# Split of the MoE experts between full and half-size blocks, and the block positions of the overflow path

A Trainium2 kernel in Tile, reviewed for correctness before it was run.

## The reference

~~~python
import math
import jax, jax.numpy as jnp
from jax import lax
import numpy as np
D_MODEL = 1024
BATCH = 1
SEQ = 512
DEPTH = 2
N_MIXERS = 2
N_LAYERS_A = (DEPTH + 1) // 2
N_LAYERS_B = DEPTH // 2
A_HEADS = 4
A_QK_DIM = D_MODEL // (2 * A_HEADS)
A_V_DIM = D_MODEL // A_HEADS
A_CHUNK = 128
A_HQ = A_HEADS * A_QK_DIM
A_HV = A_HEADS * A_V_DIM
A_IN_COLS = 2 * A_HQ + 2 * A_HV + 2 * A_HEADS
B_HEADS = 8
B_HEAD_DIM = D_MODEL // (2 * B_HEADS)
B_V_DIM = 2 * B_HEAD_DIM
B_ROT_DIM = B_HEAD_DIM // 4
ROPE_THETA = 500000.0
Q_BLOCK = 128
B_IN_COLS = 3 * D_MODEL
N_EXPERTS = 16
N_GROUPS = 4
EXPERTS_PER_GROUP = N_EXPERTS // N_GROUPS
TOP_K = 2
D_EXPERT = 512
MOE_BLOCK = 128
EPS = 1e-6
kernel_name = "hybrid_mlstm_diffattn_grouped_moe"
def _rms(x, g):
    xf = x.astype(jnp.float32)
    y = xf * lax.rsqrt(jnp.mean(xf * xf, axis=-1, keepdims=True) + EPS)
    return y * g.astype(jnp.float32)
def _chunks(t):
    b_, h_, s_ = t.shape[:3]
    t = t.reshape(b_, h_, s_ // A_CHUNK, A_CHUNK, *t.shape[3:])
    return jnp.moveaxis(t, 2, 0)
def _mlstm_chunkwise(q, k, v, i_pre, log_f):
    b_, h_, s_, dk = q.shape
    dv = v.shape[-1]
    causal = jnp.tril(jnp.ones((A_CHUNK, A_CHUNK), dtype=bool))
    def step(carry, inp):
        C, n, m = carry
        qc, kc, vc, ic, fc = inp
        b = jnp.cumsum(fc, axis=-1)
        log_d = b[..., :, None] - b[..., None, :] + ic[..., None, :]
        log_d = jnp.where(causal, log_d, -jnp.inf)
        log_inter = b + m[..., None]
        m_t = jnp.maximum(jnp.max(log_d, axis=-1), log_inter)
        d = jnp.exp(log_d - m_t[..., None])
        inter = jnp.exp(log_inter - m_t)
        s = jnp.einsum('bhtd,bhsd->bhts', qc, kc) * d
        num = jnp.einsum('bhts,bhsv->bhtv', s, vc) + inter[..., None] * jnp.einsum('bhtd,bhdv->bhtv', qc, C)
        den = jnp.sum(s, axis=-1) + inter * jnp.einsum('bhtd,bhd->bht', qc, n)
        h = num / jnp.maximum(jnp.abs(den), jnp.exp(-m_t))[..., None]
        b_last = b[..., -1]
        log_w = b_last[..., None] - b + ic
        m_new = jnp.maximum(b_last + m, jnp.max(log_w, axis=-1))
        w = jnp.exp(log_w - m_new[..., None])
        decay = jnp.exp(b_last + m - m_new)
        kw = kc * w[..., None]
        C_new = decay[..., None, None] * C + jnp.einsum('bhsd,bhsv->bhdv', kw, vc)
        n_new = decay[..., None] * n + jnp.sum(kw, axis=2)
        return (C_new, n_new, m_new), h
    init = (jnp.zeros((b_, h_, dk, dv), jnp.float32), jnp.zeros((b_, h_, dk), jnp.float32),
            jnp.zeros((b_, h_), jnp.float32))
    _, hs = lax.scan(step, init, (_chunks(q), _chunks(k), _chunks(v), _chunks(i_pre), _chunks(log_f)))
    return jnp.moveaxis(hs, 0, 2).reshape(b_, h_, s_, dv)
def _mlstm_mixer(h, w_in, b_if, h_norm, w_out):
    b_, s_, _ = h.shape
    proj = h @ w_in.astype(h.dtype)
    q = proj[..., :A_HQ].reshape(b_, s_, A_HEADS, A_QK_DIM)
    k = proj[..., A_HQ:2 * A_HQ].reshape(b_, s_, A_HEADS, A_QK_DIM)
    v = proj[..., 2 * A_HQ:2 * A_HQ + A_HV].reshape(b_, s_, A_HEADS, A_V_DIM)
    o = proj[..., 2 * A_HQ + A_HV:2 * A_HQ + 2 * A_HV]
    gates = proj[..., 2 * A_HQ + 2 * A_HV:].astype(jnp.float32) + b_if.astype(jnp.float32)
    i_pre = jnp.transpose(gates[..., :A_HEADS], (0, 2, 1))
    log_f = jax.nn.log_sigmoid(jnp.transpose(gates[..., A_HEADS:], (0, 2, 1)))
    q = jnp.transpose(q, (0, 2, 1, 3)).astype(jnp.float32)
    k = jnp.transpose(k, (0, 2, 1, 3)).astype(jnp.float32) * (A_QK_DIM ** -0.5)
    v = jnp.transpose(v, (0, 2, 1, 3)).astype(jnp.float32)
    hout = _mlstm_chunkwise(q, k, v, i_pre, log_f)
    hout = _rms(jnp.transpose(hout, (0, 2, 1, 3)), h_norm.reshape(A_HEADS, A_V_DIM))
    hout = hout.reshape(b_, s_, A_HV) * jax.nn.sigmoid(o.astype(jnp.float32))
    return hout.astype(h.dtype) @ w_out.astype(h.dtype)
def _partial_rope(t, positions):
    half = B_ROT_DIM // 2
    inv_freq = ROPE_THETA ** (-jnp.arange(0, B_ROT_DIM, 2, dtype=jnp.float32) / B_ROT_DIM)
    ang = positions.astype(jnp.float32)[..., None] * inv_freq
    cos = jnp.cos(ang)[:, :, None, None, :]
    sin = jnp.sin(ang)[:, :, None, None, :]
    x1 = t[..., :half]
    x2 = t[..., half:B_ROT_DIM]
    return jnp.concatenate([x1 * cos - x2 * sin, x2 * cos + x1 * sin, t[..., B_ROT_DIM:]], axis=-1)
def _diff_attention(h, positions, w_in, q_norm, k_norm, lam_q1, lam_k1, lam_q2, lam_k2, o_norm, w_out, layer_idx):
    b_, s_, _ = h.shape
    proj = h @ w_in.astype(h.dtype)
    q = proj[..., :D_MODEL].reshape(b_, s_, B_HEADS, 2, B_HEAD_DIM)
    k = proj[..., D_MODEL:2 * D_MODEL].reshape(b_, s_, B_HEADS, 2, B_HEAD_DIM)
    v = proj[..., 2 * D_MODEL:].reshape(b_, s_, B_HEADS, B_V_DIM).astype(jnp.float32)
    q = _partial_rope(_rms(q, q_norm), positions)
    k = _partial_rope(_rms(k, k_norm), positions)
    q = jnp.transpose(q, (0, 2, 3, 1, 4)) * (B_HEAD_DIM ** -0.5)
    k = jnp.transpose(k, (0, 2, 3, 1, 4))
    v = jnp.transpose(v, (0, 2, 1, 3))
    lam_init = 0.8 - 0.6 * math.exp(-0.3 * layer_idx)
    lam = (jnp.exp(jnp.sum(lam_q1.astype(jnp.float32) * lam_k1.astype(jnp.float32)))
           - jnp.exp(jnp.sum(lam_q2.astype(jnp.float32) * lam_k2.astype(jnp.float32))) + lam_init)
    outs = []
    for j in range(s_ // Q_BLOCK):
        s0 = j * Q_BLOCK
        e = s0 + Q_BLOCK
        sc = jnp.einsum('bhcqd,bhckd->bhcqk', q[:, :, :, s0:e], k[:, :, :, :e])
        mask = (s0 + jnp.arange(Q_BLOCK))[:, None] >= jnp.arange(e)[None, :]
        p = jax.nn.softmax(jnp.where(mask, sc, -jnp.inf), axis=-1)
        a = p[:, :, 0] - lam * p[:, :, 1]
        outs.append(jnp.einsum('bhqk,bhkv->bhqv', a, v[:, :, :e]))
    o = jnp.concatenate(outs, axis=2)
    o = _rms(o, o_norm) * (1.0 - lam_init)
    o = jnp.transpose(o, (0, 2, 1, 3)).reshape(b_, s_, D_MODEL)
    return o.astype(h.dtype) @ w_out.astype(h.dtype)
def _grouped_moe(h, w_router, router_bias, w_gu, w_down):
    b_, s_, d_ = h.shape
    n_tok = b_ * s_
    xt = h.reshape(n_tok, d_)
    scores = jax.nn.sigmoid((xt @ w_router.astype(h.dtype)).astype(jnp.float32))
    biased = (scores + router_bias.astype(jnp.float32)).reshape(n_tok, N_GROUPS, EXPERTS_PER_GROUP)
    grp_score = jnp.sum(lax.top_k(biased, 2)[0], axis=-1)
    g_sel = jnp.argmax(grp_score, axis=-1)
    in_grp = jnp.take_along_axis(biased, g_sel[:, None, None], axis=1)[:, 0]
    _, local_idx = lax.top_k(in_grp, TOP_K)
    expert_idx = g_sel[:, None].astype(jnp.int32) * EXPERTS_PER_GROUP + local_idx.astype(jnp.int32)
    gate_w = jnp.take_along_axis(scores, expert_idx, axis=1)
    gate_w = gate_w / jnp.sum(gate_w, axis=-1, keepdims=True)
    n_assign = n_tok * TOP_K
    n_blocks = (n_assign + N_EXPERTS * (MOE_BLOCK - 1) + MOE_BLOCK - 1) // MOE_BLOCK
    cap = n_blocks * MOE_BLOCK
    flat_e = expert_idx.reshape(n_assign)
    flat_tok = jnp.repeat(jnp.arange(n_tok, dtype=jnp.int32), TOP_K)
    order = jnp.argsort(flat_e, stable=True)
    sorted_e = flat_e[order]
    sorted_tok = flat_tok[order]
    sorted_w = gate_w.reshape(n_assign)[order]
    counts = jnp.bincount(flat_e, length=N_EXPERTS).astype(jnp.int32)
    starts = jnp.cumsum(counts) - counts
    padded = ((counts + MOE_BLOCK - 1) // MOE_BLOCK) * MOE_BLOCK
    pad_ends = jnp.cumsum(padded)
    pad_starts = pad_ends - padded
    dest = pad_starts[sorted_e] + (jnp.arange(n_assign, dtype=jnp.int32) - starts[sorted_e])
    buf_tok = jnp.full((cap,), n_tok, jnp.int32).at[dest].set(sorted_tok)
    x_pad = jnp.concatenate([xt, jnp.zeros((1, d_), xt.dtype)], axis=0)
    xb = x_pad[buf_tok].reshape(n_blocks, MOE_BLOCK, d_)
    block_e = jnp.minimum(jnp.searchsorted(pad_ends, jnp.arange(n_blocks, dtype=jnp.int32) * MOE_BLOCK, side='right'),
                          N_EXPERTS - 1)
    def expert_block(args):
        xblk, e = args
        gu = xblk @ w_gu[e].astype(xblk.dtype)
        act = jax.nn.silu(gu[:, :D_EXPERT]) * gu[:, D_EXPERT:]
        return act @ w_down[e].astype(xblk.dtype)
    yb = lax.map(expert_block, (xb, block_e)).reshape(cap, d_)
    contrib = yb[dest].astype(jnp.float32) * sorted_w[:, None]
    y = jax.ops.segment_sum(contrib, sorted_tok, num_segments=n_tok)
    return y.reshape(b_, s_, d_).astype(h.dtype)
def setup_inputs(seed: int = 0) -> dict:
    key = jax.random.key(seed)
    ks = jax.random.split(key, 24)
    f32 = jnp.float32
    nrm = lambda k, shape, s: jax.random.normal(k, shape, f32) * s
    offs = jax.random.randint(ks[2], (BATCH, 1), 0, 4096, dtype=jnp.int32)
    positions = offs + jnp.arange(SEQ, dtype=jnp.int32)[None, :]
    f_bias = jnp.linspace(3.0, 6.0, A_HEADS, dtype=f32)[None, :] + nrm(ks[8], (N_LAYERS_A, A_HEADS), 0.1)
    i_bias = nrm(ks[9], (N_LAYERS_A, A_HEADS), 0.1)
    return {
        "x": nrm(ks[0], (BATCH, SEQ, D_MODEL), 1.0),
        "c": nrm(ks[1], (BATCH, D_MODEL), 1.0),
        "positions": positions,
        "norm1": 1.0 + nrm(ks[3], (DEPTH, D_MODEL), 0.02),
        "norm2": 1.0 + nrm(ks[4], (DEPTH, D_MODEL), 0.02),
        "w_ada": nrm(ks[5], (DEPTH, D_MODEL, 6 * D_MODEL), 0.5 * D_MODEL ** -0.5),
        "b_ada": nrm(ks[6], (DEPTH, 6 * D_MODEL), 0.02),
        "a_w_in": nrm(ks[7], (N_LAYERS_A, D_MODEL, A_IN_COLS), D_MODEL ** -0.5),
        "a_b_if": jnp.concatenate([i_bias, f_bias], axis=-1),
        "a_h_norm": 1.0 + nrm(ks[10], (N_LAYERS_A, A_HV), 0.02),
        "a_w_out": nrm(ks[11], (N_LAYERS_A, A_HV, D_MODEL), A_HV ** -0.5),
        "b_w_in": nrm(ks[12], (N_LAYERS_B, D_MODEL, B_IN_COLS), D_MODEL ** -0.5),
        "b_q_norm": 1.0 + nrm(ks[13], (N_LAYERS_B, B_HEAD_DIM), 0.02),
        "b_k_norm": 1.0 + nrm(ks[14], (N_LAYERS_B, B_HEAD_DIM), 0.02),
        "b_lam_q1": nrm(ks[15], (N_LAYERS_B, B_HEAD_DIM), 0.1),
        "b_lam_k1": nrm(ks[16], (N_LAYERS_B, B_HEAD_DIM), 0.1),
        "b_lam_q2": nrm(ks[17], (N_LAYERS_B, B_HEAD_DIM), 0.1),
        "b_lam_k2": nrm(ks[18], (N_LAYERS_B, B_HEAD_DIM), 0.1),
        "b_o_norm": 1.0 + nrm(ks[19], (N_LAYERS_B, B_V_DIM), 0.02),
        "b_w_out": nrm(ks[20], (N_LAYERS_B, D_MODEL, D_MODEL), D_MODEL ** -0.5),
        "w_router": nrm(ks[21], (D_MODEL, N_EXPERTS), D_MODEL ** -0.5),
        "router_bias": nrm(ks[22], (N_EXPERTS,), 0.01),
        "moe_w_gu": nrm(ks[23], (DEPTH, N_EXPERTS, D_MODEL, 2 * D_EXPERT), D_MODEL ** -0.5),
        "moe_w_down": nrm(jax.random.fold_in(key, 99), (DEPTH, N_EXPERTS, D_EXPERT, D_MODEL), D_EXPERT ** -0.5),
    }
def reference(x, c, positions, norm1, norm2, w_ada, b_ada, a_w_in, a_b_if, a_h_norm, a_w_out,
              b_w_in, b_q_norm, b_k_norm, b_lam_q1, b_lam_k1, b_lam_q2, b_lam_k2, b_o_norm, b_w_out,
              w_router, router_bias, moe_w_gu, moe_w_down):
    c_act = jax.nn.silu(c.astype(jnp.float32))
    for l in range(DEPTH):
        mod = (c_act @ w_ada[l].astype(jnp.float32) + b_ada[l].astype(jnp.float32))[:, None, :]
        sh1, sc1, g1, sh2, sc2, g2 = jnp.split(mod, 6, axis=-1)
        h = (_rms(x, norm1[l]) * (1.0 + sc1) + sh1).astype(x.dtype)
        j = l // N_MIXERS
        if l % N_MIXERS == 0:
            y = _mlstm_mixer(h, a_w_in[j], a_b_if[j], a_h_norm[j], a_w_out[j])
        else:
            y = _diff_attention(h, positions, b_w_in[j], b_q_norm[j], b_k_norm[j], b_lam_q1[j], b_lam_k1[j],
                                b_lam_q2[j], b_lam_k2[j], b_o_norm[j], b_w_out[j], l)
        x = (x.astype(jnp.float32) + g1 * y.astype(jnp.float32)).astype(x.dtype)
        h = (_rms(x, norm2[l]) * (1.0 + sc2) + sh2).astype(x.dtype)
        y = _grouped_moe(h, w_router, router_bias, moe_w_gu[l], moe_w_down[l])
        x = (x.astype(jnp.float32) + g2 * y.astype(jnp.float32)).astype(x.dtype)
    return x
_drawn_inputs = setup_inputs
def setup_inputs(seed=0):
    import zlib
    import numpy as np
    out = dict(_drawn_inputs(seed))
    spreads = {}
    factors = {'norm1': 2.78,
     'a_h_norm': 3.254,
     'b_q_norm': 8.0,
     'b_k_norm': 8.0,
     'b_lam_q1': 2.977,
     'b_lam_k1': 3.399,
     'b_lam_q2': 3.238,
     'b_lam_k2': 4.015,
     'b_o_norm': 5.079}
    for name, (base, spread) in spreads.items():
        noise = np.random.default_rng([zlib.crc32(name.encode()), seed]).standard_normal(out[name].shape)
        drawn = base * np.exp(spread * noise) if base else spread * noise
        out[name] = __import__('jax').numpy.asarray(drawn.astype(out[name].dtype))
    for name, factor in factors.items():
        out[name] = (out[name] * factor).astype(out[name].dtype)
    return out
~~~

## The kernel before

This version passed the check below.

Parts that the change does not touch are left out, as marked.

~~~python
import math
from contextlib import ExitStack, nullcontext
from itertools import chain, islice
import numpy as np
import concourse.bass as bass
import concourse.tile as tile
from concourse import mybir
from concourse.bass import ds
from concourse._compat import with_exitstack
F32 = mybir.dt.float32
F32R = mybir.dt.float32r
BF16 = mybir.dt.bfloat16
I32 = mybir.dt.int32
AF = mybir.ActivationFunctionType
ALU = mybir.AluOpType
AX = mybir.AxisListType
PSUM = bass.MemoryType.PSUM
DRAM = bass.MemoryType.DRAM
P = 128
S = 512
D = 1024
NT = S // P
NK = D // P
EPS = 1e-6
NEG = -1e30
AH = 4
ADV = 256
AQK = 512
BH = 8
BHD = 64
ROPE_HALF = 8
ROPE_THETA = 500000.0
NE = 16
EPG = 4
DE = 512
OOB = 2048
NS = 3
NBIG = 6
ND = NE - NS
NSM = ND - NBIG
CS = 64
N_RAW = 4
N_RAW2 = 7
N_LO = 2
N_EARLY = 3, 5
N_LAST = 1, 0
MAGIC = 12582912.0
C1 = 6.28125
C2 = float(np.float32(np.round((2 * math.pi - C1) * 2.0 ** 18) * 2.0 ** -18))
C3 = float(np.float32(2 * math.pi - C1 - C2))
@with_exitstack
def trunk(ctx, tc, x, c, positions, norm1, norm2, w_ada, b_ada, a_w_in, a_b_if, a_h_norm, a_w_out,
          b_w_in, b_q_norm, b_k_norm, b_lam_q1, b_lam_k1, b_lam_q2, b_lam_k2, b_o_norm, b_w_out,
          w_router, router_bias, moe_w_gu, moe_w_down, out, upto=99):
    nc = tc.nc
    V, A, T, G, SP = nc.vector, nc.scalar, nc.tensor, nc.gpsimd, nc.sync
    const = ctx.enter_context(tc.tile_pool(name="const", bufs=1))
    raws = ctx.enter_context(tc.tile_pool(name="raws", bufs=N_RAW))
    wsp = ctx.enter_context(tc.tile_pool(name="wsp", bufs=3))
    small = ctx.enter_context(tc.tile_pool(name="small", bufs=2))
    dram = ctx.enter_context(tc.tile_pool(name="dram", bufs=1, space=DRAM))
    ps_mm = ctx.enter_context(tc.tile_pool(name="ps_mm", bufs=4, space=PSUM))
    ps_y = ctx.enter_context(tc.tile_pool(name="ps_y", bufs=2, space=PSUM))
    ps_t = ctx.enter_context(tc.tile_pool(name="ps_t", bufs=2, space=PSUM))
    def mm_tile(name):
        return ps_mm.tile([P, 512], F32, tag="mm", name=name)
    def y_tile(name):
        return ps_y.tile([P, 512], F32, tag="y", name=name)
    def t_tile(name):
        return ps_t.tile([P, 512], F32, tag="t", name=name)
    queue = []
    clock = [0, 0]
    def later(delay, fn):
        clock[1] += 1
        queue.append((clock[0] + delay * 1.5, clock[1], fn))
    def run_first():
        first = min(queue, key=lambda q: q[:2])
        queue.remove(first)
        first[2]()
    def step(most=2):
        clock[0] += 1
        for _ in range(most):
            if queue and min(q[0] for q in queue) <= clock[0]:
                run_first()
    def drain():
        while queue:
            clock[0] = max(clock[0], min(q[0] for q in queue))
            run_first()
    live = {}
    def take(what, most):
        while live.get(what, 0) >= most:
            run_first()
        live[what] = live.get(what, 0) + 1
    def give(what):
        live[what] -= 1
    start = wsp.tile([P, 4, P], F32, tag="whi", name="start")
    crow, vrow, vrow2, jp = start[0:NK, 0], start[:, 1], start[0:16, 2], start[:, 3]
    SP.dma_start(crow, c.rearrange("o (r p) -> (o r) p", p=P))
    xt = []
    for t in range(NT):
        x_t = const.tile([P, D], F32, name=f"x{t}")
        SP.dma_start(x_t, x[0, t * P:(t + 1) * P, :])
        xt.append(x_t)
        if t < 3:
            SP.dma_start((vrow[0:96], vrow[96:112], vrow2)[t],
                         (b_ada, norm1, norm2)[t].rearrange("l (r p) -> (l r) p", p=P))
    def past(dst):
        G.iota(dst, pattern=[[1, P]], base=0, channel_multiplier=-1, allow_small_or_imprecise_dtypes=True)
    ident = const.tile([P, P], F32, name="ident")
    before = const.tile([P, P], BF16, name="before")
    ones_b = const.tile([P, P], BF16, name="ones_b")
    V.memset(ones_b, 1.0)
    ones_f = const.tile([P, P], F32, name="ones_f")
    V.memset(ones_f, 1.0)
    nhalf = const.tile([P, 16], F32, name="nhalf")
    V.memset(nhalf, -0.5)
    past(jp)
    V.tensor_scalar(ident, jp, 0.0, None, op0=ALU.is_equal)
    V.tensor_scalar(before, jp, 0.0, None, op0=ALU.is_gt)
    pc = t_tile("pc")
    T.transpose(pc[:, 0:NK], crow, ident[0:NK, 0:NK])
    cact = const.tile([P, NK], F32, name="cact")
    A.activation(cact, pc[:, 0:NK], AF.Silu)
    pv = t_tile("pv")
    T.transpose(pv[:, 0:112], vrow[0:112, :], ident[0:112, 0:112])
    T.transpose(pv[:, 112:128], vrow2, ident[0:16, 0:16])
    vcol = const.tile([P, P], F32, name="vcol")
    V.tensor_copy(vcol, pv[:, 0:P])
    badc = vcol[:, 0:96].rearrange("p (l j k) -> p l j k", l=2, j=6)
    n1c = vcol[:, 96:112].rearrange("p (l k) -> p l k", l=2)
    n2c = vcol[:, 112:128].rearrange("p (l k) -> p l k", l=2)
    wrt = const.tile([P, NK, NE], F32, name="wrt")
    rbias = const.tile([P, NE], F32, name="rbias")
    eidx = const.tile([P, NE], F32, name="eidx")
    left = const.tile([P, EPG, EPG], F32, name="left")
    jidx = const.tile([P, 16, NE], F32, name="jidx")
    full = const.tile([1, NT, NE], F32, name="full")
    twin = const.tile([CS, P], F32, name="twin")
    hoff = const.tile([P, 1], F32, name="hoff")
    marks = const.tile([P, 2, NT, 2], F32, name="marks")
    gw = const.tile([P, 2, NT], F32, name="gw")
    awr = const.tile([P, NK, NE], F32, name="awr")
    swr = const.tile([P, NE], F32, name="swr")
    slot = const.tile([P, P], F32, name="slot")
    h2ds, yds = [], []
    for l in range(2):
        h2ds.append(dram.tile([S, D], F32, name=f"h2d{l}"))
        yds.append(dram.tile([2 * S, D], F32, name=f"yd{l}"))
# ... lines 149 to 171 left out
    def load(src, a, n, name, where=None, after=None):
        pool, tag, bufs = where or (raws, "raw", N_RAW)
        raw = pool.tile([P, a, n], F32, tag=tag, name=name, bufs=bufs)
# ... lines 175 to 179 left out
    def split(raw, a, n, name, on=V):
        hi = wsp.tile([P, a, n], F32R, tag="whi", name=name + "h")
        lo = wsp.tile([P, a, n], F32R, tag="wlo", name=name + "l", bufs=N_LO)
# ... lines 183 to 193 left out
    mod = const.tile([P, 2, 6, NK], F32, name="mod")
    def ada(l, j):
        if room[2]:
            room[2].pop()()
        acc = room[0].tile([P, D], F32, tag="acc", name=f"acc{l}{j}", bufs=room[1])
# ... lines 199 to 219 left out
    def ada_sums(l, j, acc):
        cs = small.tile([P, 2, 4], F32, tag="cs", name=f"cs{l}{j}", bufs=2)
        column_sums(cs, (acc[:, 0:512], acc[:, 512:]), f"psada{l}{j}")
        V.tensor_tensor(mod[:, l, j], cs.rearrange("p a k -> p (a k)"), badc[:, l, j], op=ALU.add)
    def ada_half(hf, where):
        accs = []
        for i, j in enumerate((1, 0)):
            acc = room[0].tile([P, D], F32, tag="acc", name=f"acc0{j}{hf}", bufs=2)
# ... lines 228 to 240 left out
        def sums():
            cs = small.tile([P, 2, 4], F32, tag="cs", name=f"cs0{hf}", bufs=2)
# ... lines 243 to 249 left out
    def modscale(l, j, nrm, name):
        a = small.tile([P, NK], F32, tag="modscale", name=name, bufs=4)
# ... lines 252 to 260 left out
    def rstd_of(src, ncol, count, name):
        r = small.tile([P, ncol], F32, tag=f"rstd{ncol}", name=name, bufs=4)
# ... lines 263 to 265 left out
    def normed_T(l, t, pool, junk, dst, rows, bank):
        ss = small.tile([P, 1], F32, tag="ss", name=f"ss{l}{t}", bufs=4)
# ... lines 268 to 274 left out
        rrow = pool.tile([P, P], F32, tag="rot", name=f"rrows{l}{t}", bufs=2)
# ... lines 276 to 279 left out
    def operand(pool, shape, name):
        return [[pool.tile(shape, F32R, tag=f"h{c}{i}", name=f"{name}{c}{i}") for i in range(2)] for c in "hl"]
# ... lines 282 to 285 left out
    def scale_of(l, k4):
        a1 = small.tile([P, 4], F32, tag="modscale", name=f"a1_{l}{k4.start}", bufs=4)
# ... lines 288 to 396 left out
    def mlstm(outer, mods):
# ... lines 398 to 400 left out
        with ExitStack() as st:
            soon = st.enter_context(tc.tile_pool(name="soon0", bufs=1))
            pool = st.enter_context(tc.tile_pool(name="mls", bufs=1))
            room[0:2] = soon, 2
            xT = pool.tile([P, NK, S], F32, tag="xnT", name="xnT0")
            rows = [y_tile(f"rrow0{i}") for i in range(2)]
            for t in range(NT):
                normed_T(0, t, pool, pool.tile([P, D], F32, tag="xn", name=f"sq0{t}"), xT[:, :, t * P:(t + 1) * P], rows, mm_tile)
# ... lines 409 to 416 left out
            upto_f = pool.tile([P, P], F32, name="upto_f")
            past(upto_f)
            maskT = pool.tile([P, P], F32, name="maskT")
            V.tensor_scalar(maskT, upto_f, 0.0, NEG, op0=ALU.is_lt, op1=ALU.mult)
            V.tensor_scalar(upto_f, upto_f, 0.0, None, op0=ALU.is_ge)
            wg_raw = pool.tile([P, NK, 2 * AH], F32, name="wg_raw")
            hold(wg_raw[:, 0, 0:1], 0)
            SP.dma_start(wg_raw, wk(w_in[:, 3072:3080]))
            bif = pool.tile([P, 2 * AH], F32, name="bif")
            hn = pool.tile([P, D], F32, name="hn")
            later(12, moe_constants)
            gt = lambda name: pool.tile([P, NT, AH], F32, name=name)
            NCH = NT * AH
            av, wv, ie, dec, enm, nm, b, bl = (gt(n) for n in ("av", "wv", "ie", "dec", "enm", "nm", "b", "bl"))
            as4 = lambda ps, o: ps[:, o:o + NCH].rearrange("p (t h) -> p t h", t=NT)
            def gates_split():
# ... lines 433 to 436 left out
                wg = pool.tile([P, NK, 4 * AH], F32R, name="wg")
# ... lines 438 to 440 left out
            def gates_logits(wg):
# ... lines 442 to 446 left out
                gT = pool.tile([16, S], F32, name="gT")
                A.activation(gT, psg[0:16], AF.Copy)
                later(2, lambda: gates_turn(gT))
            def gates_turn(gT):
# ... lines 451 to 454 left out
                ga = pool.tile([P, NT, 2 * AH], F32, name="ga")
# ... lines 456 to 478 left out
            def gates_rows():
                psa = t_tile("psa")
                T.transpose(psa[0:NCH, 0:P], av.rearrange("p t h -> p (t h)"), ident)
                ar = pool.tile([NCH, P], F32, name="ar")
                cm = pool.tile([NCH, P], F32, name="cm")
# ... lines 484 to 486 left out
            def gates_cols(cm):
# ... lines 488 to 491 left out
                mp = pool.tile([P, NT + 1, AH], F32, name="mp")
# ... lines 493 to 508 left out
            qT = soon.tile([P, AH, S], F32, tag="qT", name="qT")
            kT = soon.tile([P, AH, S], F32, tag="kT", name="kT")
# ... lines 511 to 516 left out
            va = pool.tile([P, NT, AH, ADV + 1], F32, tag="xn", name="va")
            V.memset(va[:, :, :, ADV:ADV + 1], 1.0)
            later(8, lambda: attention_constants(pool))
            hrows = [pool.tile([P, 2, D], F32, tag="h8", name=f"hrow{q}", bufs=2) for q in range(2)]
            hrow = lambda t: hrows[t // 2][:, t % 2]
            core = pool.tile([P, NK, S], F32, tag="xnT", name="core").rearrange("p k s -> p (k s)")
            W = 2 * (ADV + 1)
# ... lines 524 to 528 left out
            def prep(g, i):
# ... lines 530 to 535 left out
                dT = pool.tile([P, 2, P], F32, tag="dT", name=f"dT{g}{i}", bufs=2)
                V.tensor_tensor(dT, ps[:, 0:2 * P].rearrange("p (h t) -> p h t", h=2),
                                maskT[:, None, :].to_broadcast([P, 2, P]), op=ALU.add)
                if i:
                    qis[g, i] = pool.tile([P, 2, P], F32, tag="qi", name=f"qi{g}{i}", bufs=2)
# ... lines 541 to 547 left out
                sTs[g, i] = pool.tile([P, 2, P], F32, tag="sT", name=f"sT{g}{i}", bufs=3)
# ... lines 549 to 558 left out
            def numer(g, i):
# ... lines 560 to 567 left out
                r = pool.tile([P, 2], F32, tag="r2", name=f"r2{g}{i}", bufs=2)
# ... lines 569 to 572 left out
                ss = pool.tile([P, 2], F32, tag="ss2", name=f"ss2{g}{i}", bufs=2)
                for n in range(2):
                    junk = pool.tile([P, ADV], BF16, tag="jk", name=f"jk{i}{n}", bufs=1)
# ... lines 576 to 630 left out
    TURNS = ((0, 4), (4, 2), (6, 2))
    lam_init = 0.8 - 0.6 * math.exp(-0.3)
    R2 = 2 * ROPE_HALF
    def rope_tables(pool):
        pos_i = pool.tile([P, NT], I32, name="pos_i")
        hold(pos_i[:, 0:1])
        SP.dma_start(pos_i, positions[0, :].rearrange("(t p) -> p t", p=P))
        pos = pool.tile([P, NT], F32, name="pos")
        V.tensor_copy(pos, pos_i)
        freq = pool.tile([P, ROPE_HALF], F32, name="freq")
# ... lines 641 to 643 left out
        ang, n, r, q = (pool.tile(shape, F32, name=nm) for nm in ("ang", "nturn", "rem", "quad"))
# ... lines 645 to 658 left out
    def attention_constants(pool):
        sin, cos = rope_tables(pool)
        lamv = pool.tile([P, 4, BHD], F32, name="lamv")
# ... lines 662 to 664 left out
        lam2 = pool.tile([P, 2], F32, name="lam2")
        nlam = const.tile([P, 1], F32, name="nlam")
# ... lines 667 to 672 left out
        onr = const.tile([P, 1], F32, name="onr")
# ... lines 674 to 676 left out
        for nm, w in (("q", b_q_norm), ("k", b_k_norm)):
            wr = pool.tile([P, R2], F32, name=f"wr{nm}")
            hold(wr[:, 0:1])
            SP.dma_start(wr, w[0:1, 0:R2].to_broadcast([P, R2]))
            wc = const.tile([P, 1], F32, name=f"wc{nm}")
# ... lines 682 to 685 left out
            tab = const.tile([P, NT, 2 * R2], F32, name=f"tab{nm}")
# ... lines 687 to 695 left out
    def attention(outer, mods):
# ... lines 697 to 700 left out
        with ExitStack() as st:
            soon = st.enter_context(tc.tile_pool(name="soon1", bufs=1))
            pool = st.enter_context(tc.tile_pool(name="att", bufs=1))
            room[0:2] = soon, 1
            qTs, kTs, vs = ([p.tile([P, n, S], F32, name=f"{nm}{n}") for p, n in ((soon, BH - 2), (pool, 2))]
# ... lines 706 to 709 left out
            maskW = pool.tile([P, S], F32, name="maskW")
# ... lines 711 to 715 left out
            for t in range(NT):
                x = pool.tile([P, NK, P], F32, tag=f"orow{t}", name=f"xnT1{t}")
                normed_T(1, t, pool, soon.tile([P, D], F32, tag="acc", name=f"sq1{t}"), x, rows, mm_tile if t % 2 else t_tile)
                modulated_tokens(x, h, t, a1)
            orow = [pool.tile([P, BH, P], F32, tag=f"orow{j}", name=f"orow{j}") for j in range(NT)]
            oss = pool.tile([P, NT, BH], F32, name="oss")
            turns, turned = [], set()
            pending = {(j, h0): nh for j in range(NT) for h0, nh in TURNS}
            def evac_qk(t, ps, dst, tab, wc, h0, nh):
                ng, n = 2 * nh, nh * P
                take("qrow", 3)
                row = pool.tile([P, 512], F32, tag="qrow", name="qrow", bufs=3)[:, 0:n]
                sq = pool.tile([P, 512], F32, tag="p1", name="qsq", bufs=3)[:, 0:n]
                ss = pool.tile([P, 8], F32, tag="qss", name="qss", bufs=3)[:, 0:ng]
# ... lines 730 to 735 left out
                rot = pool.tile([P, 8, R2], F32, tag="rot", name="rot", bufs=2)[:, 0:ng]
# ... lines 737 to 749 left out
            def scores(j, h):
# ... lines 751 to 754 left out
                mx = pool.tile([P, 6], F32, tag="mx", name=f"mx{j}{h}", bufs=4)
                for cc in range(2):
# ... lines 757 to 760 left out
                    p = pool.tile([P, S], F32, tag=f"p{cc}", name=f"p{j}{h}{cc}", bufs=3)
# ... lines 762 to 773 left out
            def probs_T(j, h, p0, mx):
# ... lines 775 to 780 left out
                aT = pool.tile([P, S], F32, tag="aT", name=f"aTs{j}{h}", bufs=2)
                A.activation(aT[:, 0:n], pt[:, 0:n], AF.Copy)
                later(2, lambda: values(j, h, aT, mx))
            def values(j, h, aT, mx):
# ... lines 785 to 791 left out
                junk = pool.tile([P, P], BF16, tag="ojk", name="ojk")
# ... lines 793 to 806 left out
            def heads_turn(j, h0, nh):
# ... lines 808 to 813 left out
                o32 = pool.tile([P, S], F32, tag="aT", name="o32", bufs=2)[:, 0:n]
# ... lines 815 to 842 left out
    def ranks(pool, dst, v, n):
        shape = [P, n, EPG, EPG]
        other, own = v[:, :, None, :].to_broadcast(shape), v[:, :, :, None].to_broadcast(shape)
        gt, eq = (pool.tile(shape, F32, tag=f"{nm}{n}", name=nm, bufs=1) for nm in ("gt", "eq"))
# ... lines 847 to 851 left out
    def route(l, ahead, pool, h2d):
        a2 = modscale(l, 4, n2c[:, l], f"a2_{l}")
        arow, srow = (pool.tile([P, D], F32, name=n) for n in ("arow", "srow"))
# ... lines 855 to 865 left out
        eid, pk = (ahead.tile([P, 2, NT], F32, name=n) for n in ("eid", "pk"))
        lst = ahead.tile([P, 2, NS], I32, name="lst")
        count = ahead.tile([P, NE], F32, name="count")
        past = ahead.tile([1, 1], I32, name="past")
        exc = ahead.tile([P, NE], F32, name="exc")
        lstd = ahead.tile([P, 2, ND], I32, name="lstd")
        ids = ahead.tile([1, ND], I32, name="ids")
        gates = ahead.tile([P, NS + ND], F32, name="gates")
        rows2 = ahead.tile([P, NSM], I32, name="rows2")
        twins = ahead.tile([P, 3, NSM], F32, name="twins")
        dyn = slice(NS, NE)
        ohb = pool.tile([P, NT, NE], BF16, name="ohb")
        xgs = [ahead.tile([P, D], F32, name=f"xg{i}") for i in range(2)]
        cols = pool.tile([P, 4, NE], F32, name="cols")
        sums = cols[:, 0:2].rearrange("p c e -> p (c e)")
        sg = cols[:, 2]
        byrank = pool.tile([P, 3, ND], F32, name="byrank")
        psr, rst = {}, {}
        g4 = lambda v: v.rearrange("p t (g e) -> p (t g) e", e=EPG)
        def tile_done(t):
            h2 = pool.tile([P, D], F32, name=f"h2{t}") if t < 2 else xgs[t - 2]
            xT = pool.tile([P, NK, P], F32, tag="h2T", name=f"x2T{t}", bufs=2)
# ... lines 888 to 890 left out
            ss = small.tile([P, 1], F32, tag="ss", name=f"sse{l}{t}", bufs=4)
# ... lines 892 to 917 left out
        def choose(q):
            r3 = lambda n: pool.tile([P, 2, NE], F32, tag=n, name=n, bufs=2)
# ... lines 920 to 925 left out
            pairs = pool.tile([P, 8, 6], F32, tag="pairs", name="pairs", bufs=2)
            gs = pool.tile([P, 2, 4], F32, tag="gs", name="gs", bufs=2)
            grk = pool.tile([P, 2, 4], F32, tag="grk", name="grk", bufs=2)
# ... lines 929 to 936 left out
            oh = pool.tile([P, 2, 2, NE], F32, tag="oh", name="oh", bufs=2)
# ... lines 938 to 941 left out
        def place(q, sc, oh):
# ... lines 943 to 952 left out
                    T.matmul(psp[:, 2 * NE:3 * NE], ones_b, ohb[:, t], start=t == 0, stop=t == NT - 1)
            told = pool.tile([P, 4, 2, NE], F32R, tag="told", name="told", bufs=1)
            V.tensor_tensor(told, oh4[:, :, None, :].to_broadcast([P, 4, 2, NE]),
                            marks[:, q][:, :, :, None].to_broadcast([P, 4, 2, NE]), op=ALU.mult)
            tmp = pool.tile([P, 2, 2, NE], F32, tag="tmp4", name="tmp4", bufs=1)
            tmp4 = tmp.rearrange("p k t e -> p (k t) e")
            V.tensor_tensor(tmp, psp[:, None, 0:2 * NE].rearrange("p o (t e) -> p o t e", t=2).to_broadcast(
                [P, 2, 2, NE]), oh, op=ALU.mult)
            V.tensor_reduce(pk[:, q], tmp4, axis=AX.X, op=ALU.add)
            hot = small.tile([P, 4, P], F32R, tag="sel", name="hot", bufs=1)
            psl = y_tile(f"psl{q}")[:, 0:2 * NE]
            for n in range(4):
                V.tensor_scalar(hot[:, n], slot, pk[:, q, n:n + 1], None, op0=ALU.is_equal)
                T.matmul(psl, hot[:, n], told[:, n].rearrange("p c e -> p (c e)"), start=n == 0, stop=n == 3)
            if q == 0:
                V.tensor_copy(sums, psl)
            else:
                V.scalar_tensor_tensor(lst, psl.rearrange("p (c e) -> p c e", c=2)[:, :, 0:NS], float(OOB),
                                       cols[:, 0:2, 0:NS], op0=ALU.add, op1=ALU.add)
                V.tensor_copy(count, psp[:, 2 * NE:3 * NE])
                V.tensor_tensor(sums, sums, psl, op=ALU.add)
            later(1, lambda: weigh(q, sc, oh, tmp, hot))
            if q:
                order()
        def order():
            square = [P, ND, ND]
            work = pool.tile([P, NK * P], F32, tag="h2T", name="work", bufs=2)
            N2 = ND * ND
            perm, turned = (work[:, i * N2:(i + 1) * N2].rearrange("p (r e) -> p r e", r=ND) for i in range(2))
            turned = turned[0:1]
            later(1, lambda: by_rank(perm, work[:, 2 * N2:5 * N2]))
            key = pool.tile([P, ND], F32, name="key")
            rk = pool.tile([P, ND], F32, name="rank")
            V.scalar_tensor_tensor(key, count[:, dyn], float(NE), eidx[:, dyn], op0=ALU.mult, op1=ALU.subtract)
            V.tensor_tensor(perm, key[:, None, :].to_broadcast(square), key[:, :, None].to_broadcast(square),
                            op=ALU.is_gt)
            V.tensor_reduce(rk, perm, axis=AX.X, op=ALU.add)
            V.tensor_scalar(exc[:, 0:NS], count[:, 0:NS], -float(P), None, op0=ALU.add)
            big = pool.tile([P, ND], F32, name="big")
            V.tensor_scalar(big, rk, float(NBIG), -float(P - CS), op0=ALU.is_lt, op1=ALU.mult)
            V.scalar_tensor_tensor(exc[:, dyn], count[:, dyn], -float(CS), big, op0=ALU.add, op1=ALU.add)
            over = pool.tile([1, NT, NE], F32, name="over")
            V.tensor_tensor(over, exc[0:1, None, :].to_broadcast([1, NT, NE]), full, op=ALU.is_gt)
            nb = pool.tile([1, 1], F32, name="npast")
            V.tensor_reduce(nb, over.rearrange("p b e -> p (b e)"), axis=AX.X, op=ALU.add)
            V.tensor_copy(past, nb)
            V.tensor_tensor(perm, rk[:, None, :].to_broadcast(square), eidx[:, 0:ND, None].to_broadcast(square),
                            op=ALU.is_equal)
            idf = pool.tile([1, ND], F32, name="idf")
            V.tensor_tensor(turned, perm[0:1], eidx[0:1, None, dyn].to_broadcast([1, ND, ND]), op=ALU.mult)
            V.tensor_reduce(idf, turned, axis=AX.X, op=ALU.add)
            V.tensor_copy(ids, idf)
        def by_rank(perm, moved):
            cube = [P, 3, ND, ND]
            moved = moved.rearrange("p (c r e) -> p c r e", c=3, r=ND)
            V.tensor_tensor(moved, cols[:, 0:3, None, dyn].to_broadcast(cube), perm[:, None].to_broadcast(cube),
                            op=ALU.mult)
            V.tensor_reduce(byrank, moved, axis=AX.X, op=ALU.add)
            V.tensor_scalar(lstd, byrank[:, 0:2], float(OOB), None, op0=ALU.add)
            V.tensor_copy(gates[:, 0:NS], sg[:, 0:NS])
            V.tensor_copy(gates[:, NS:], byrank[:, 2])
            ps = y_tile("twins")[:, 0:3 * NSM].rearrange("p (c r) -> p c r", c=3)
            T.matmul(ps, twin, byrank[0:CS, :, NBIG:], start=True, stop=True)
            V.tensor_scalar(rows2, ps[:, 0], 2.0, hoff, op0=ALU.mult, op1=ALU.add)
            V.tensor_copy(twins, ps)
        def weigh(q, sc, oh, tmp, hot):
            w = gw[:, q]
            tmp4 = tmp.rearrange("p k t e -> p (k t) e")
            V.tensor_tensor(tmp, sc[:, None].to_broadcast([P, 2, 2, NE]), oh, op=ALU.mult)
            V.tensor_reduce(w, tmp4, axis=AX.X, op=ALU.add)
            rt = pool.tile([P, 2], F32, tag="rt", name="rt", bufs=2)
            V.tensor_tensor(rt, w[:, 0:2], w[:, 2:4], op=ALU.add)
            V.reciprocal(rt, rt)
            for k in range(2):
                V.tensor_tensor(w[:, 2 * k:2 * k + 2], w[:, 2 * k:2 * k + 2], rt, op=ALU.mult)
            V.tensor_tensor(tmp4, eidx[:, None, :].to_broadcast([P, 4, NE]), oh.rearrange("p k t e -> p (k t) e"),
                            op=ALU.mult)
            V.tensor_reduce(eid[:, q], tmp4, axis=AX.X, op=ALU.add)
            shares = pool.tile([P, 4, NE], F32, tag="shares", name="shares", bufs=1)
            V.tensor_tensor(shares, oh.rearrange("p k t e -> p (k t) e"), w[:, :, None].to_broadcast([P, 4, NE]),
                            op=ALU.mult)
            psg = y_tile(f"psg{q}")[:, 0:NE]
            for n in range(4):
                T.matmul(psg, hot[:, n].bitcast(F32), shares[:, n], start=n == 0, stop=n == 3)
            if q == 0:
                V.tensor_copy(sg, psg)
            else:
                V.tensor_tensor(sg, sg, psg, op=ALU.add)
        return tile_done, xgs, lst, lstd, ids, gates, rows2, twins, count, exc, past, pk, eid
    def overflow_blocks(pool, count, exc, trip):
        nb = pool.tile([P, NE], F32, name="nb")
        cum = pool.tile([P, NE], F32, name="cum")
        gt = pool.tile([P, NE], F32, name="gt")
        V.tensor_scalar(nb, exc, 0.0, None, op0=ALU.is_gt)
        for q in (1, 2, 3):
            V.tensor_scalar(gt, exc, float(q * P), None, op0=ALU.is_gt)
            V.tensor_tensor(nb, nb, gt, op=ALU.add)
        V.tensor_tensor_scan(cum, ones_f[:, 0:NE], nb, 0.0, op0=ALU.mult, op1=ALU.add)
        le = pool.tile([P, 16, NE], F32, tag="act", name="le")
        V.tensor_tensor(le, cum[:, None, :].to_broadcast([P, 16, NE]), jidx, op=ALU.is_le)
        eb = pool.tile([P, 2, 16], F32, name="eb")
        V.tensor_reduce(eb[:, 0], le, axis=AX.X, op=ALU.add)
        V.tensor_tensor(le, le, nb[:, None, :].to_broadcast([P, 16, NE]), op=ALU.mult)
        V.tensor_reduce(eb[:, 1], le, axis=AX.X, op=ALU.add)
        V.scalar_tensor_tensor(eb[:, 1], eb[:, 1], -1.0, jidx[:, :, 0], op0=ALU.mult, op1=ALU.add)
        V.tensor_scalar(eb[:, 1], eb[:, 1], 1.0, None, op0=ALU.add)
        now = pool.tile([P, 16], F32, name="now")
        mine = pool.tile([P, 2], F32, name="mine")
        V.tensor_scalar(now, jidx[:, :, 0], trip, None, op0=ALU.is_equal)
        V.tensor_tensor(eb, eb, now[:, None, :].to_broadcast([P, 2, 16]), op=ALU.mult)
        V.tensor_reduce(mine, eb, axis=AX.X, op=ALU.add)
        off = pool.tile([P, 1], F32, name="off")
        V.tensor_tensor(cum, count, exc, op=ALU.subtract)
        V.scalar_tensor_tensor(cum, eidx, mine[:, 0:1], cum, op0=ALU.is_equal, op1=ALU.mult)
        V.tensor_reduce(off, cum, axis=AX.X, op=ALU.add)
        V.scalar_tensor_tensor(off, mine[:, 1:2], float(P), off, op0=ALU.mult, op1=ALU.add)
        return mine, off
    def sequence(l, ids):
        at = {}
        def rows_of(w, e, c):
            if e < NS:
                return wk(w[l, e, c * 256:(c + 1) * 256, :])
            if e not in at:
                at[e] = SP.value_load(ids[0][0:1, e - NS:e - NS + 1], min_val=0, max_val=NE - 1)
            return wk(w[l, ds(at[e], 1), c * 256:(c + 1) * 256, :].rearrange("o k n -> (o k) n"))
        gu = lambda e, c: rows_of(moe_w_gu, e, c)
        dn = lambda e, c: rows_of(moe_w_down, e, c)
        yield from (gu(0, 0), gu(0, 1))
        for e in range(NE):
            yield from (gu(e, 2), gu(e, 3))
            if e + 1 < NE:
                yield from (gu(e + 1, 0), gu(e + 1, 1))
            yield from (dn(e, 0), dn(e, 1))
    class Prefetch:
        def __init__(self, l, early, ahead, outer):
            self.ids = []
            self.parts, self.n, self.ready = sequence(l, self.ids), 0, []
            self.outer = [(outer, f"h{c}{i}", 1) for i in range(2) for c in "hl"]
            self.slots = [(early if i < N_EARLY[l] else ahead, f"raw2{i}", 1) for i in range(N_RAW2)] + self.outer[:2] + [None] * N_RAW + self.outer[2:]
        def more(self, n=1, after=None):
            for part in islice(self.parts, n):
                self.ready.append(load(part, 2, D, f"we{self.n}", self.slots[self.n % len(self.slots)], after))
                self.n += 1
    def moe(l, pool, grow, fetch, xgs, lst, lstd, ids, gates, rows2, twins, count, exc, past, pk, eid):
        h2d, yd = h2ds[l], yds[l]
        ydh = yd.rearrange("r (h d) -> (r h) d", h=2)
        fetch.ids.append(ids)
        FIRST = NS + NBIG
        lists = lambda c, e: lst[:, c, e:e + 1] if e < NS else lstd[:, c, e - NS:e - NS + 1]
        def gather(itok, xg, n=P):
            G.indirect_dma_start(out=xg[0:n], out_offset=None, in_=h2d[:, :],
                                 in_offset=bass.IndirectOffsetOnAxis(ap=itok[0:n], axis=0),
                                 bounds_check=S - 1, oob_is_err=False)
        def rows_in(e):
            gather(lists(1, e), xgs[e % 2], P if e < FIRST else CS)
        def start(nm, few=False):
            return ([], mm_tile("pg" + nm)) if few else ([], mm_tile("pg" + nm), mm_tile("pu" + nm))
        def turn_few(state, xg, e, nm):
            ps = t_tile(f"xT{nm}")
            for k in range(NK):
                T.transpose(ps[:, k * CS:(k + 1) * CS], xg[0:CS, k * P:(k + 1) * P], ident[0:CS, 0:CS])
            x = pool.tile([P, NK, CS], F32, tag=f"xh{(e + 1) % 2}", name="xf" + nm)
            A.activation(x, ps.rearrange("p (k t) -> p k t", k=NK), AF.Copy)
            state[0].append(x)
        def gate_up_few(state, part, chunks, nm, meanwhile=None):
            (x,), pgu = state
            for ch in chunks:
                raw = part(ch)
                for k in range(2):
                    kt = ch * 2 + k
                    w = raw(k).rearrange("p o (g h c) -> p (o g) h c", g=2, h=2)
                    for hf in range(2):
                        T.matmul(pgu[hf * CS:(hf + 1) * CS].rearrange("p (g c) -> p g c", g=2), x[:, kt], w[:, :, hf],
                                 start=kt == 0, stop=kt == NK - 1)
                    if meanwhile and kt == NK - 2:
                        meanwhile()
        def activate_few(state, nm):
            _, pgu = state
            act = pool.tile([P, DE // 2], F32, tag="act", name="act" + nm)
            A.activation(act, pgu[:, 0:256], AF.Silu)
            V.tensor_tensor(act, act, pgu[:, 256:512], op=ALU.mult)
            return act
        def act_T_few(act, nm):
            ps = t_tile("aT" + nm)
            for c in range(2):
                T.transpose(ps[:, c * P:(c + 1) * P], act[:, c * P:(c + 1) * P], ident)
            aT = pool.tile([P, 2, P], F32, tag="ahi", name="aT" + nm)
            A.activation(aT, ps[:, 0:2 * P].rearrange("p (c t) -> p c t", c=2), AF.Copy)
            return aT
        def project_down_few(aT, part, nm):
            py = y_tile("py" + nm)
            for ch in range(2):
                raw = part(ch)
                for k in range(2):
                    w = raw(k)
                    for hf in range(2):
                        T.matmul(py[hf * CS:(hf + 1) * CS], aT[:, k, ch * CS:(ch + 1) * CS],
                                 w[:, 0, hf * 512:(hf + 1) * 512], start=ch + k == 0, stop=ch + k == 2)
            return py
        def weighted_few(py, e):
            yo = pool.tile([P, 512], F32, tag="yo", name=f"yo{e}", bufs=3)
            V.scalar_tensor_tensor(yo, py, twins[:, 2, e - FIRST:e - FIRST + 1], grow2, op0=ALU.mult, op1=ALU.mult)
            return yo
        def keep_few(py, e):
            si = G.indirect_dma_start(out=ydh, out_offset=bass.IndirectOffsetOnAxis(
                ap=rows2[:, e - FIRST:e - FIRST + 1], axis=0), in_=weighted_few(py, e), in_offset=None,
                bounds_check=4 * S - 1, oob_is_err=False)
            for o in scattered:
                tc.declare_no_dep(si.ins, o.ins, reason="each assignment has a row of its own")
            scattered.append(si)
        def add_few(py, e, banks):
            yo = weighted_few(py, e)
            sel = pool.tile([P, NT, P], F32, tag=f"xl{e % 2}", name=f"self{e}")
# ... lines 1166 to 1175 left out
        def turn(state, xg, hf, nm):
# ... lines 1177 to 1180 left out
            xhi, xlo = (pool.tile([P, 4, P], F32R, tag=f"x{c}{hf}", name=f"x{c}{hf}{nm}") for c in "hl")
# ... lines 1182 to 1201 left out
        def activate(state, nm, parts=1):
            _, pg, pu = state
            act = pool.tile([P, DE], F32, tag="act", name="act" + nm)
# ... lines 1205 to 1208 left out
        def act_T(act, nm, parts=1):
            ahi = pool.tile([P, 4, P], F32R, tag="ahi", name="ahi" + nm)
            alo = pool.tile([P, 4, P], F32R, tag="alo", name="alo" + nm)
# ... lines 1212 to 1227 left out
        def yo_tile(nm):
            return pool.tile([P, D], F32, tag="yo", name="yo" + nm, bufs=3)
# ... lines 1230 to 1235 left out
        def block(e, b, nm):
            msk = pool.tile([P, 8], F32, tag="msk", name="msk")
            mk = pool.tile([P, 8, 3], F32, tag="mk", name="mk")
            at = pool.tile([P, 8], F32, tag="at", name="at")
# ... lines 1240 to 1246 left out
            for n in range(8):
                hot = pool.tile([P, P], F32, tag="hotf", name="hotf")
                V.tensor_scalar(hot, slot, at[:, n:n + 1], None, op0=ALU.is_equal)
                T.matmul(ps[:, 0:3], hot, mk[:, n], start=n == 0, stop=n == 7)
            ls = pool.tile([P, 3, 1], F32, name="lsb" + nm)
            lf = pool.tile([P, 2, 1], F32, name="lfb" + nm)
            rows = pool.tile([P, 2], I32, tag="rows", name="rows" + nm)
# ... lines 1254 to 1260 left out
        def results(py, gate, token, nm):
            sel = small.tile([P, NT, P], F32R, tag="sel", name="sel" + nm, bufs=1)
# ... lines 1263 to 1265 left out
            hi = wsp.tile([P, D], F32R, tag="whi", name=f"yoh{nm}")
            lo = wsp.tile([P, D], F32R, tag="wlo", name=f"yol{nm}", bufs=N_LO)
# ... lines 1268 to 1281 left out
        def overflow():
            trip = pool.tile([P, 1], F32, name="trip")
            V.memset(trip, 0.0)
            nblk = nc.values_load(past[0:1, 0:1], min_val=0, max_val=15)
            mi = pool.tile([1, 1], I32, name="mi")
# ... lines 1287 to 1303 left out
        def combine():
            for t in range(NT):
                src = yd[t * 2 * P:(t + 1) * 2 * P, :].rearrange("(p k) d -> p k d", k=2)
                for k in range(2):
                    yk = wsp.tile([P, D], F32, tag="whi", name=f"yk{t}{k}")
# ... lines 1309 to 1326 left out
        for e in range(NE):
            nm, nx, nxt = f"e{e}", f"e{e + 1}", None
            few = e >= FIRST
            if e == FIRST:
                grow2 = pool.tile([P, 512], F32, tag="alo", name="grow2")
# ... lines 1332 to 1367 left out
    def layer(l, w_out, st):
        if True:
            outer = st.enter_context(tc.tile_pool(name=f"outer{l}", bufs=1, side="right"))
            grow = lambda: outer.tile([P, D], F32, tag="grow", name=f"grow{l}")
# ... lines 1372 to 1383 left out
            early, ahead = (st.enter_context(tc.tile_pool(name=f"{n}{l}", bufs=1)) for n in ("early", "ahead"))
            fetch = Prefetch(l, early, ahead, outer)
            with tc.tile_pool(name=f"rt{l}", bufs=1, side="right") as pool:
# ... lines 1387 to 1399 left out
        if upto > 2 * l + 1:
            pool = st.enter_context(tc.tile_pool(name=f"moe{l}", bufs=1))
# ... lines 1402 to 1409 left out
_INS = ['x', 'c', 'positions', 'norm1', 'norm2', 'w_ada', 'b_ada', 'a_w_in', 'a_b_if', 'a_h_norm', 'a_w_out',
        'b_w_in', 'b_q_norm', 'b_k_norm', 'b_lam_q1', 'b_lam_k1', 'b_lam_q2', 'b_lam_k2', 'b_o_norm', 'b_w_out',
        'w_router', 'router_bias', 'moe_w_gu', 'moe_w_down']
_OUTS = [((1, 512, 1024), 'float32')]
def kernel(**inputs):
# ... lines 1415 to 1418 left out
    for name in _INS:
        a = np.ascontiguousarray(inputs[name])
        arrays[f"in_{name}_dram"] = a
        args.append(nc.dram_tensor(f"in_{name}_dram", a.shape, mybir.dt.from_np(a.dtype), kind="ExternalInput").ap())
    for i, (shape, dtype) in enumerate(_OUTS):
        dt = mybir.dt.from_np(np.dtype(dtype))
        args.append(nc.dram_tensor(f"out_{i}_dram", shape, dt, kind="ExternalOutput").ap())
# ... lines 1426 to 1431 left out
~~~

## The change

The change keeps only the most loaded dynamically ordered expert on the full 128-row path. The other twelve go through the 64-row path, which packs both column halves of a matmul onto the partitions. Assignments beyond an expert's capacity go to the overflow loop, which handles them in blocks of 128. The start of such a block is computed as the expert's own capacity plus whole blocks counted from zero.

~~~diff
--- before.py
+++ after.py
@@ -34,9 +34,9 @@
 EPG = 4
 DE = 512
 OOB = 2048
 NS = 3
-NBIG = 6
+NBIG = 1
 ND = NE - NS
 NSM = ND - NBIG
 CS = 64
 N_RAW = 4
@@ -1054,9 +1054,8 @@
         V.tensor_reduce(eb[:, 0], le, axis=AX.X, op=ALU.add)
         V.tensor_tensor(le, le, nb[:, None, :].to_broadcast([P, 16, NE]), op=ALU.mult)
         V.tensor_reduce(eb[:, 1], le, axis=AX.X, op=ALU.add)
         V.scalar_tensor_tensor(eb[:, 1], eb[:, 1], -1.0, jidx[:, :, 0], op0=ALU.mult, op1=ALU.add)
-        V.tensor_scalar(eb[:, 1], eb[:, 1], 1.0, None, op0=ALU.add)
         now = pool.tile([P, 16], F32, name="now")
         mine = pool.tile([P, 2], F32, name="mine")
         V.tensor_scalar(now, jidx[:, :, 0], trip, None, op0=ALU.is_equal)
         V.tensor_tensor(eb, eb, now[:, None, :].to_broadcast([P, 2, 16]), op=ALU.mult)
~~~

## The check

The check is the build for the chip, then a run in the instruction-level simulator with its race detector on. The run must end, and the outputs must be finite and agree with the reference within bounds. The ways it can end:

A. it passes
B. a data race: two accesses to the same memory (SBUF, PSUM or DRAM) that nothing orders, a PSUM bank conflict among them
C. a semaphore race: a wait that different increments can meet, or an increment or clear that is not ordered with a wait and can change what the wait sees
D. deadlock or hang: instructions wait on each other for ever, whether the build finds the cycle, the simulator stops, or the run times out
E. NaN or inf turns up in an output or on the way
F. wrong values: finite, but they differ from the reference by more than the check allows
G. a read of memory that was never written or still holds another tile's data, or an access out of bounds
H. the build refuses the kernel: no space, an operand or instruction that the hardware rules do not allow, or a check of the builder such as low-precision accumulation
I. the chip stops the program with an error

## The review, before the run

**Shapes under `NBIG = 1`.** `ND` is 13, `NSM` becomes 12 and `FIRST` becomes 4.
- `rows2` is `[P, 12]` and `twins` is `[P, 3, 12]`.
- The PSUM slice `[:, 0:3 * NSM]` is 36 columns, and `byrank[0:CS, :, NBIG:]` supplies 3 × 12. They match.
- Columns `e - FIRST` run 0 to 11, in range.
- `lists` and `sequence` index by `NS`, so they do not move.
- SBUF grows by roughly a hundred bytes per partition in `ahead`. This is a small risk if the layout is full to the last bytes.

**Overflow trips.** With six big experts the loop may never have run. Now it surely matters: 1024 assignments over 16 experts average 64, and twelve experts hold only 64. About half of them should need a block.
- Twelve small experts at 65, one big at 65 or more and one static at 129 already use 974 assignments. About 13 blocks is therefore the ceiling.
- That fits `max_val=15` and the 16 rows of `jidx`.
- One expert has at most 512 assignments, so `exc` is at most 448, or four blocks. The tests at 0, 128, 256 and 384 cover that.

**Block position, the deleted line.** `exc` is count − 128 for static and big experts. For small ones it is count − 64, since `big` subtracts a further `P - CS` only where `rk < NBIG`. So `count - exc` is the capacity, 128 or 64.
- `eb[:, 0]` counts the experts with `cum <= j`, which gives the expert of block j.
- `eb[:, 1]` becomes j minus the blocks of earlier experts, so the first overflow block is 0.
- `off = mine[:, 1] * P + capacity` then starts at 64 for a small expert and covers ranks 64 to 191.
- With the old `+ 1.0` it would start at 192 and drop ranks 64 to 191. The old line is harmless only when no block runs.
- `before` uses `is_gt`, so ranks are zero-based, in keeping with first lists that fill slots from 0. The removal is consistent with this, provided the hidden body of `block` subtracts `off` from `pk`.

**Parity of slots.** `FIRST` goes from 9 to 4, so the first small expert takes `xh1` instead of `xh0`. Expert 3 uses `xh1` for its second half.
- Tile holds the write of `x` until those matmuls release the slot. They do not depend on `x`, so this is a wait and not a cycle.
- `xgs[e % 2]` alternates as before.
- `grow2` takes the `alo` slot after expert 3 in the same way as it did after expert 8.

**Scatter.** There are now up to twelve `keep_few` scatters per layer, declared independent. Each assignment has one expert and one rank, hence distinct rows. Empty slots should fall beyond `4 * S - 1`, as they did before.

**Unwritten or stale rows.**
- `xgs` are fully written by `tile_done` before any gather, so skipped out-of-bounds rows hold finite data.
- `combine` reads all of `yd`. If overflow results are added through `results` and not scattered, those rows of `yd` need a prefill. This is a guess from the names, since the lines that use them are not shown: Layer 0 already adds its last expert by `add_few` (`N_LAST = 1, 0`), so unscattered rows must already be handled there. Layer 1 is the less certain case.

**Numerics.** Small experts multiply plain fp32 operands, where the full path uses hi/lo splits. Row numbers and ranks are small integers, exact in fp32. Block sizes do not change the mathematical sum.

**Least trusted place.** The overflow loop deserves the least trust. It may run here for the first time, and parts of `block`, `results` and the loop are not shown. The visible arithmetic is right only without the deleted increment.

Chances: A 70%, B 2%, C 1%, D 3%, E 4%, F 14%, G 2%, H 3%, I 1%.

Forecast: A

## The result

The version passed the check.

## An earlier try

An earlier version of this change produced NaN or inf:

~~~text
NonfiniteError: yd0_125 has 13312 nan elements, 10.15625%
~~~

From that version to this one:

~~~diff
--- before.py
+++ after.py
@@ -1049,19 +1049,18 @@
             V.tensor_tensor(nb, nb, gt, op=ALU.add)
         V.tensor_tensor_scan(cum, ones_f[:, 0:NE], nb, 0.0, op0=ALU.mult, op1=ALU.add)
         le = pool.tile([P, 16, NE], F32, tag="act", name="le")
         V.tensor_tensor(le, cum[:, None, :].to_broadcast([P, 16, NE]), jidx, op=ALU.is_le)
         eb = pool.tile([P, 2, 16], F32, name="eb")
         V.tensor_reduce(eb[:, 0], le, axis=AX.X, op=ALU.add)
         V.tensor_tensor(le, le, nb[:, None, :].to_broadcast([P, 16, NE]), op=ALU.mult)
         V.tensor_reduce(eb[:, 1], le, axis=AX.X, op=ALU.add)
         V.scalar_tensor_tensor(eb[:, 1], eb[:, 1], -1.0, jidx[:, :, 0], op0=ALU.mult, op1=ALU.add)
-        V.tensor_scalar(eb[:, 1], eb[:, 1], 1.0, None, op0=ALU.add)
         now = pool.tile([P, 16], F32, name="now")
         mine = pool.tile([P, 2], F32, name="mine")
         V.tensor_scalar(now, jidx[:, :, 0], trip, None, op0=ALU.is_equal)
         V.tensor_tensor(eb, eb, now[:, None, :].to_broadcast([P, 2, 16]), op=ALU.mult)
         V.tensor_reduce(mine, eb, axis=AX.X, op=ALU.add)
         off = pool.tile([P, 1], F32, name="off")
         V.tensor_tensor(cum, count, exc, op=ALU.subtract)
         V.scalar_tensor_tensor(cum, eidx, mine[:, 0:1], cum, op0=ALU.is_equal, op1=ALU.mult)
         V.tensor_reduce(off, cum, axis=AX.X, op=ALU.add)
~~~

## Which parts matter

Each of these was run through the same check:

- the change without its part at lines 38 to 38 (from `NBIG = 6`) of the kernel before: passed the check
- the change without its part at lines 1058 to 1058 (from `V.tensor_scalar(eb[:, 1], eb[:, 1], 1.0, None, op0=ALU.add)`) of the kernel before: produced NaN or inf ("NonfiniteError: yd0_125 has 13312 nan elements, 10.15625%")

## Why

**Block position, the riskiest place, decided by runs.** `eb[:, 1]` ends as j minus the blocks of earlier experts, through `V.scalar_tensor_tensor(eb[:, 1], eb[:, 1], -1.0, jidx[:, :, 0], op0=ALU.mult, op1=ALU.add)`. An expert's first overflow block therefore has position 0. `V.tensor_tensor(cum, count, exc, op=ALU.subtract)` gives the capacity: 64 for a small expert, 128 for a big or static one. `off` is position times 128 plus capacity, so a small expert's first block starts at rank 64 and covers 64 to 191.

The small slip is the line `V.tensor_scalar(eb[:, 1], eb[:, 1], 1.0, None, op0=ALU.add)`. With it the block starts at 64 + 128 = 192, and ranks 64 to 191 have no block.

The earlier try had `NBIG = 1` with that line in place and reported "yd0_125 has 13312 nan elements, 10.15625%". That is 13 × 1024 out of 128 × 1024. `combine` reads `yd` in pieces of 128 tokens for one choice `k`, each row 1024 wide. The count fits 13 assignments in one such piece whose rows nobody had written. Removing the line alone makes the version pass.

**Why the old line did no harm before.** With `NBIG = 6` the kernel passes both with the line and without it. The position therefore made no visible difference there, which is what one expects if no overflow block was needed. The failing try shows that `NBIG = 1` does need at least one on this input. No run printed the number of trips.

**Count of blocks.** Twelve small experts at 65, the big one at 65 and a static one at 129 use 974 of the 1024 assignments and need 13 blocks. The 50 that remain do not buy another one. A second block of a small expert costs 128 more, a block of the big one 64 more, and another static block at least 128. So 13 is under `max_val=15` and under the 16 rows of `jidx`. What a bound below the needed count would do was not run.

**Which ranks a list takes.** `V.tensor_scalar(big, rk, float(NBIG), -float(P - CS), op0=ALU.is_lt, op1=ALU.mult)` and `FIRST = NS + NBIG` both use `NBIG`. The capacity in `exc` therefore agrees with the row limit `P if e < FIRST else CS`. If they disagreed, ranks would be done twice or left out (not run).

**Shapes and slots.** `NSM` becomes 12. `rows2`, `twins`, the 36 PSUM columns and `byrank[0:CS, :, NBIG:]` all follow it, and `e - FIRST` runs from 0 to 11. Reuse of the `xh`, `alo` and `yo` slots is ordered by Tile. The build succeeded, so the layout had room.

**Scatters.** `keep_few` declares its scatters independent of one another. That is sound if each assignment has one expert and one rank, hence rows of its own, and empty slots fall out of bounds (the fill of `hoff` is not printed). The race detector reported nothing.

**What is not settled.** Parts of `block`, `results`, `overflow` and `combine` are left out, so how overflow rows reach `yd` cannot be read. The runs show only that those rows were missing in the failing try and cause no fault now. Routings with other loads, or with several blocks for one expert, are not shown.

## On a chip

The runs show one set of results, and the number of overflow trips depends on the routing, so other loads remain open on a chip. By the Trainium skill's "DMA: Bandwidth & Descriptors", a destination row repeated within one indirect scatter keeps one writer's data; the code avoids this only as long as each assignment has a row of its own and empty slots lie past the bound. Whether an unwritten `yd` row on a chip would show up as NaN, as it did in the simulator, is not shown.

## The review in hindsight

The forecast was right. The deciding step was to work the start of a block out with numbers: "With the old `+ 1.0` it would start at 192 and drop ranks 64 to 191. The old line is harmless only when no block runs." The earlier try and the run with only the `NBIG` part are the same code, and the unwritten rows they report agree with the first sentence. The two passes at `NBIG = 6` agree with the second.

There is a real flaw. On unwritten rows the review said "Layer 0 already adds its last expert by `add_few` (`N_LAST = 1, 0`), so unscattered rows must already be handled there" and called layer 1 less certain. Whatever is done for the last expert's rows does not extend to rows that an overflow block skips, and `N_LAST` counts weight parts to fetch, not experts added by `add_few`. The NaN was found in `yd0`, and `name=f"yd{l}"` makes that layer 0.

The chances follow the same gap: F had 14% and E 4%, although the plain slip in this area leaves rows of `yd` unwritten and ends in E. The visible part of `combine` takes every row of `yd` piece by piece, which pointed that way.

## What to carry to other kernels

When a capacity constant is lowered, look for the spill path that it brings to life: with `NBIG = 6` both forms of the block position passed, and with `NBIG = 1` only one did. Work out the first trip of that path with numbers, checking that its first rank is exactly the capacity of the main path. Where a later step reads a whole buffer that many scatters fill, a skipped index can leave an unwritten row, and in the simulator the number of bad elements divided by the row width tells how many unwritten rows the reported piece held; other pieces may hold more.
